# A change to a kernel

A Trainium2 kernel in Tile. Each change is traced through the code before it is run; then its result is given, and at the end why.

## The inputs

From the reference program:

~~~python
D_MODEL = 1024
BATCH = 1
SEQ = 1024
DEPTH = 1
DEC_BATCH = 8
DEC_SEQ = 1
PAST_LEN = 8192
PAGE_SIZE = 128
D_SSM = D_MODEL // 2
GROUP = 16
N_GROUPS = D_SSM // GROUP
P_STATE = 64
D_CONV = D_MODEL // 2
CONV_W = 31
D_FF = -(-8 * D_MODEL // (3 * 256)) * 256
D_IN = D_SSM + 2 * D_CONV + 2 * D_MODEL
DT_MIN = 1e-3
DT_MAX = 1e-1
EPS = 1e-6
kernel_name = "s5_conformer_gated_hybrid_step"
_first_inputs = setup_inputs
_narrow_inputs = setup_inputs
~~~

The reference program's inputs, by name, type and shape:

~~~text
x_prompt: float32 [1, 1024, 1024]
x_sample: float32 [8, 1, 1024]
state_ssm_re: float32 [1, 8, 32, 64]
state_ssm_im: float32 [1, 8, 32, 64]
state_conv: float32 [1, 8, 30, 512]
g_mix: float32 [1, 1024]
w_in: float32 [1, 1024, 3584]
ssm_a_re: float32 [1, 32, 64]
ssm_a_im: float32 [1, 32, 64]
ssm_log_dt: float32 [1, 32]
ssm_b_re: float32 [1, 32, 64, 16]
ssm_b_im: float32 [1, 32, 64, 16]
ssm_c_re: float32 [1, 32, 16, 64]
ssm_c_im: float32 [1, 32, 16, 64]
ssm_d: float32 [1, 512]
w_glu: float32 [1, 512, 2048]
conv_w: float32 [1, 31, 512]
conv_b: float32 [1, 512]
conv_ln_g: float32 [1, 512]
conv_ln_b: float32 [1, 512]
w_pw: float32 [1, 512, 1024]
w_out: float32 [1, 1024, 1024]
g_ffn: float32 [1, 1024]
w_ff_in: float32 [1, 1024, 5632]
w_ff_out: float32 [1, 2816, 1024]
g_final: float32 [1024]
~~~

## The kernel

This version passes the check below. Parts that the changes do not touch are left out, as marked.

~~~python
from contextlib import ExitStack
import concourse.bass as bass
import concourse.tile as tile
from concourse import mybir
from concourse.masks import make_identity
from concourse._compat import with_exitstack
F32 = mybir.dt.float32
F32R = mybir.dt.float32r
I32 = mybir.dt.int32
AF = mybir.ActivationFunctionType
ALU = mybir.AluOpType
MUL, ADD, SUB, MAXI, MINI = ALU.mult, ALU.add, ALU.subtract, ALU.max, ALU.min
P = 128
D = 1024
G = 32
NS = 64
TOK = 1032
MAGIC = 12582912.0
SIN_C = (-0.1666666716337204, 0.00833333283662796, -0.00019841086759697646,
         2.7536436846276047e-06, -2.4079518823327817e-08)
EXP_C = (1.0, 0.5, 0.1666666716337204, 0.04166635125875473, 0.008333282545208931,
         0.0013941391371190548, 0.0001990792661672458)
TWO_PI = (6.28125, 0.0019354820251464844, -1.7484555314695172e-07)
LN2 = (0.693145751953125, 1.428606765330187e-06)
PI = 3.1415927410125732
GELU_A = 1.5957691216057308
GELU_B = 0.07135481627159509
class S5:
    def __init__(self, tc, pool, ps, ins, ident, zi, zd):
        self.tc, self.nc, self.sp, self.ps = tc, tc.nc, pool, ps
        self.ident, self.zi, self.zd = ident, zi, zd
        self.tp = self.bp = None
        (self.sre, self.sim, self.a_re, self.a_im, self.log_dt, self.b_re, self.b_im,
         self.c_re, self.c_im, self.d) = ins
    def t(self, shape, name, tag=None, bufs=1, dt=F32):
        if name[0] == "~":
            return self.tp.tile(shape, dt, name=name[1:], tag=name[1:], bufs=bufs)
        return (self.sp if self.bp is None else self.bp).tile(shape, dt, name=name, tag=tag or name, bufs=bufs)
    def exp(self, out, x, n):
        V = self.nc.vector
# ... lines 41 to 55 left out
    def cmul(self, o_re, o_im, ar, ai, br, bi, shape):
        V = self.nc.vector
# ... lines 58 to 71 left out
    def load_a(self, dma):
        self.an = self.t([G, 2, 2, NS], "~an")
        self.ldt = self.t([P, G], "~ldt")
        dma.dma_start(self.ldt, self.log_dt[0:1, :].to_broadcast([P, G]))
        for i, a in enumerate((self.a_re, self.a_im)):
            dma.dma_start(self.an[:, i], a[0][:, None, :].to_broadcast([G, 2, NS]))
    def load_b(self, dma):
        self.cn = []
        for i, c in enumerate((self.c_re, self.c_im)):
            t = self.t([P, 4, 2, NS], "~cn", bufs=2)
            src = c[0].rearrange("(q g) c p -> (g c) q p", q=4)
            for r in range(2):
                dma.dma_start(t[:, :, r], src)
            self.cn.append(t)
        self.B = []
        for i, b in enumerate((self.b_re, self.b_im)):
            t = self.t([P, G, 16], f"B{i}")
            dma.dma_start(t[0:64], b[0].rearrange("g p c -> p g c"))
            dma.dma_start(t[64:128], t[0:64])
            self.B.append(t)
        self.dn = self.t([16, 512], "dn")
        dma.dma_start(self.dn, self.d[0:1, :].to_broadcast([16, 512]))
# ... lines 94 to 96 left out
    def prep(self):
        nc, V, A, T = self.nc, self.nc.vector, self.nc.scalar, self.nc.tensor
        ident = self.ident
        ps = self.ps.tile([P, 512], F32, name="pa", tag="ms")
# ... lines 101 to 104 left out
        are, aim = aa[:, 0], aa[:, 1]
# ... lines 106 to 147 left out
        pw = self.t([P, 2, 9, G], "pw")
        nc.gpsimd.memset(pw[:, 0, 0], 1.0)
        nc.gpsimd.memset(pw[:, 1, 0], 0.0)
        for k in range(4):
            for r in range(2):
# ... lines 153 to 175 left out
        for i in range(8):
            nc.gpsimd.tensor_copy(pr[:, :, i], pw[:, :, 7 - i])
        qq = self.t([P, 2, 8, G], "~qq")
        qb = [q2[:, r:r + 1].to_broadcast([P, 8, G]) for r in range(2)]
        self.cmul(qq[:, 0], qq[:, 1], pr[:, 0], pr[:, 1], qb[0], qb[1], [8, G])
        self.C1 = self.t([P, 8, G], "C1")
        self.C2 = self.t([P, 8, G], "C2")
        A.copy(self.C1[0:64], qq[0:64, 0])
        A.copy(self.C1[64:128], qq[64:128, 1])
        A.mul(self.C2[0:64], qq[0:64, 1], -1.0)
        A.copy(self.C2[64:128], qq[64:128, 0])
        self.D1 = self.t([P, 8, G], "D1")
        self.D2 = self.t([P, 8, G], "D2")
        A.copy(self.D1[0:64], pw[0:64, 0, 1:9])
        A.mul(self.D1[64:128], pw[64:128, 1, 1:9], -1.0)
        A.mul(self.D2[0:64], pw[0:64, 1, 1:9], -1.0)
        A.mul(self.D2[64:128], pw[64:128, 0, 1:9], -1.0)
        self.ei = self.t([P, 2, G], "ei")
        A.mul(self.ei[0:64, 0], pw[0:64, 1, 1], -1.0)
        A.copy(self.ei[64:128, 0], pw[64:128, 1, 1])
        ec = self.t([P, 2, 16, 16], "ec")
        es = self.t([P, 2, 16, 16], "es")
        self.ec, self.es = ec, es
        nc.gpsimd.memset(ec[:, :, :, 0:1], 1.0)
        nc.gpsimd.memset(es[:, :, :, 0:1], 0.0)
        tt = [self.t([P, 2, 16, 8], f"~dt{i}") for i in range(4)]
        cf = cs[:, :, 128:240].rearrange("p a (k g) -> p a k g", g=16)
        for k in range(4):
            w = 2 ** k
            if k < 3:
                cb, sb_ = (cf[:, r, k:k + 5:4][:, :, :, None].to_broadcast([P, 2, 16, w]) for r in range(2))
                es_ = slice(0, 2)
            else:
                cb, sb_ = (cf[:, r, k:k + 1][:, :, :, None].to_broadcast([P, 1, 16, w]) for r in range(2))
                es_ = slice(0, 1)
            lo, hi = slice(0, w), slice(w, 2 * w)
            ta, tb, tc_, td = (t[:, es_, :, 0:w] for t in tt)
            V.tensor_tensor(ta, ec[:, es_, :, lo], cb, MUL)
# ... lines 214 to 219 left out
        for i in range(2):
            ps = self.ps.tile([P, 512], F32, name="pc", tag="ms")
            for q_ in range(4):
                T.transpose(ps[:, q_ * P:(q_ + 1) * P], self.cn[i][:, q_].rearrange("p a s -> p (a s)"), ident)
            t = self.t([P, G, 16], f"CT{i}")
            A.copy(t.rearrange("p g c -> p (g c)"), ps)
            self.C.append(t)
        self.Cc = self.t([P, G, 16], "Cc")
        A.copy(self.Cc[0:64], self.C[0][0:64])
        A.mul(self.Cc[64:128], self.C[1][64:128], -1.0)
        V.tensor_tensor(self.dn.rearrange("p (g c) -> p g c", g=G),
                        self.dn.rearrange("p (g c) -> p g c", g=G),
                        ident[0:16, None, 0:16].to_broadcast([16, G, 16]), MUL)
        ps = self.ps.tile([P, 512], F32, name="ph", tag="ms")
# ... lines 234 to 237 left out
        self.h0 = self.t([P, 2, 8, G], "h0")
        A.copy(self.h0.rearrange("p r s g -> p (r s g)"), ps)
        self.xs = self.t([P, G, 8], "xs")
        self.hf = self.t([P, G], "hf")
    def coef(self, m):
        nc, V, A, T, SY = self.nc, self.nc.vector, self.nc.scalar, self.nc.tensor, self.nc.sync
        self.E, self.Q, self.cosi = [], [], []
        def build(out, s1, s2, k1, k2, gs):
            tmp = self.t([P, 4, 8, 16], "tmp", bufs=1)
            a = [s[:, gs, None, :].to_broadcast([P, 4, 8, 16]) for s in (s1, s2)]
            c = [k[:, :, gs].rearrange("p i g -> p g i")[:, :, :, None].to_broadcast([P, 4, 8, 16])
                 for k in (k1, k2)]
            V.tensor_tensor(out, a[0], c[0], MUL)
            V.tensor_tensor(tmp, a[1], c[1], MUL)
            V.tensor_tensor(out, out, tmp, ADD)
        pk = self.ps.tile([P, 512], F32, name="pk", tag="ms")
        for h in range(2):
            b = 2 * m + h
            gs = slice(4 * b, 4 * b + 4)
            W = self.t([P, 4, 8, 16], "W", bufs=1)
            build(W, self.B[0], self.B[1], self.C1, self.C2, gs)
            Wf = W.rearrange("p g i c -> p g (i c)")
            pe = self.ps.tile([P, 512], F32, name="pe", tag="ms")
            for g in range(4):
                T.transpose(pe[:, g * P:(g + 1) * P], Wf[:, g], self.ident)
                T.matmul(pk[:, 64 * h + g * 16:64 * h + (g + 1) * 16], Wf[:, g], self.Cc[:, 4 * b + g],
                         start=True, stop=False)
                T.matmul(pk[:, 64 * h + g * 16:64 * h + (g + 1) * 16], self.zd,
                         self.dn[:, (4 * b + g) * 16:(4 * b + g + 1) * 16], start=False, stop=True)
            E = self.t([P, 4, P], "E", bufs=2)
            A.copy(E.rearrange("p g s -> p (g s)"), pe)
            self.E.append(E)
        kv = self.t([P, 8, 16], "kv", bufs=1)
        A.copy(kv.rearrange("p g c -> p (g c)"), pk[:, :128])
        self.M = [self.t([P, 4, 8, 16], "M", bufs=3) for _ in range(2)]
        for h in range(2):
            nc.gpsimd.tensor_copy(self.M[h][:, :, 7], kv[:, 4 * h:4 * h + 4])
        for q in range(2):
            pm = self.ps.tile([P, 512], F32, name="pm", tag="ms")
            ks = range(4 * q, 4 * q + 4) if q == 0 else range(4, 7)
            for i, k in enumerate(ks):
                s = 7 - k
                T.matmul(pm[:, i * P:(i + 1) * P], self.zi[:, 16 * s:16 * s + P],
                         kv.rearrange("p g c -> p (g c)"), start=True, stop=True)
            n = len(ks)
            pv = pm[:, :n * P].rearrange("p (k g c) -> p g k c", k=n, g=8)
            for h in range(2):
                A.copy(self.M[h][:, :, 4 * q:4 * q + n], pv[:, 4 * h:4 * h + 4])
        pc = self.t([P, 3, 4, 8, 16], "pc", bufs=1)
        sl = slice(4 * m, 4 * m + 4)
        e1 = [e[:, 0, sl, None, :].to_broadcast([P, 4, 8, 16]) for e in (self.ec, self.es)]
        e2 = [e[:, 1, sl, 0:8][:, :, :, None].to_broadcast([P, 4, 8, 16]) for e in (self.ec, self.es)]
        V.tensor_tensor(pc[:, 0], e1[0], e2[0], MUL)
        V.tensor_tensor(pc[:, 2], e1[1], e2[1], MUL)
# ... lines 292 to 295 left out
        A.mul(pc[:, 2], pc[:, 1], -1.0)
        pv = pc.rearrange("p s (b i) x y -> p s b (i x y)", i=2)
        for h in range(2):
            b = 2 * m + h
            gs = slice(4 * b, 4 * b + 4)
            t = self.t([P, 2, 4, P], "cosi", bufs=2)
            for hi_ in range(2):
                d = t[:, :, 2 * hi_:2 * hi_ + 2].rearrange("p s i n -> p s (i n)")
                SY.dma_start(d[0:64], pv[64 * hi_:64 * hi_ + 64, 0:2, h])
                SY.dma_start(d[64:128], pv[64 * hi_:64 * hi_ + 64, 0:3:2, h])
            self.cosi.append(t)
            Q = self.t([P, 4, 8, 16], "Q", bufs=2)
            build(Q, self.C[0], self.C[1], self.D1, self.D2, gs)
            self.Q.append(Q)
    def batch(self, b, U, gy_dma):
        nc, V, A, T = self.nc, self.nc.vector, self.nc.scalar, self.nc.tensor
        gs = slice(4 * b, 4 * b + 4)
        h_ = b % 2
        E, Q = self.E[h_], self.Q[h_]
        M = self.M[h_]
        co, si = self.cosi[h_][:, 0], self.cosi[h_][:, 1]
        X = self.t([P, 4, P], "X", tag="XY", bufs=5)
        Y = self.t([P, 4, P], "Y", tag="XY", bufs=5)
        for h in range(2):
            px = self.ps.tile([P, 512], F32, name="px", tag="ms")
            for g in range(2):
                T.matmul(px[:, g * 136:g * 136 + 136], E[:, 2 * h + g], U[:, 2 * h + g, 0:136],
                         start=True, stop=True)
            pv = px[:, :272].rearrange("p (g n) -> p g n", g=2)
            A.copy(X[:, 2 * h:2 * h + 2], pv[:, :, 8:136])
            A.copy(self.xs[:, 4 * b + 2 * h:4 * b + 2 * h + 2], pv[:, :, 0:8])
        def swap(dst, src):
            nc.sync.dma_start(dst[0:64], src[64:128])
            nc.sync.dma_start(dst[64:128], src[0:64])
        swap(Y, X)
        V.tensor_tensor(X, X, co, MUL)
        V.tensor_tensor(Y, Y, si, MUL)
        V.tensor_tensor(X, X, Y, ADD)
        for g in range(4):
            r8 = self.mag[:, 3, 4 * b + g:4 * b + g + 1].to_broadcast([P, P])
            V.tensor_tensor_scan(Y[:, g], r8, X[:, g], 0.0, MUL, ADD)
        swap(X, Y)
        V.tensor_tensor(Y, Y, co, MUL)
        V.tensor_tensor(X, X, si, MUL)
        H = self.t([P, 4, 136], "H", bufs=2)
        nc.gpsimd.memset(H[:, :, 0:1], 0.0)
        V.tensor_tensor(H[:, :, 1:128], Y[:, :, 0:127], X[:, :, 0:127], SUB)
        V.tensor_tensor(self.hf[:, gs], Y[:, :, 127], X[:, :, 127], SUB)
        nc.gpsimd.tensor_copy(H[:, :, 128:136], self.h0[:, 0, :, gs].rearrange("p s g -> p g s"))
        gy = self.t([P, 4, 136], "gy", bufs=2)
        Mf = M.rearrange("p g k c -> p g (k c)")
        Qf = Q.rearrange("p g k c -> p g (k c)")
        for h in range(2):
            py = self.ps.tile([P, 512], F32, name="py", tag="ms")
            for g in range(2):
                o = py[:, g * 136:g * 136 + 136]
                T.matmul(o, Qf[:, 2 * h + g], H[:, 2 * h + g], start=True, stop=False)
                T.matmul(o, Mf[:, 2 * h + g], U[:, 2 * h + g, 8:144], start=False, stop=True)
            o = py[:, :272]
            z = gy[:, 2 * h:2 * h + 2].rearrange("p g n -> p (g n)")
            A.activation(z, o, AF.Square)
            V.scalar_tensor_tensor(z, z, GELU_A / GELU_B, o, ADD, MUL)
            A.activation(z, z, AF.Sigmoid, scale=GELU_B)
            V.tensor_tensor(z, z, o, MUL)
        gy_dma(b, gy)
    def finish(self, rep, imp, res, ims):
        nc, V, A, T = self.nc, self.nc.vector, self.nc.scalar, self.nc.tensor
        ps = self.ps.tile([P, 512], F32, name="pf", tag="ms")
        T.transpose(ps[:G, :P], self.hf, self.ident)
        fo = self.t([G, P], "fo", tag="XY", bufs=5)
        A.copy(fo, ps[:G, :P])
        nc.sync.dma_start(rep[0, 0], fo[:, 0:64])
        nc.sync.dma_start(imp[0, 0], fo[:, 64:128])
        hn = self.t([P, 8, G], "hn", tag="XY", bufs=5)
        h2 = self.t([P, 8, G], "h2", tag="XY", bufs=5)
        V.tensor_tensor(hn, self.h0[:, 0], self.pw[:, 0, 1:2].to_broadcast([P, 8, G]), MUL)
        V.tensor_tensor(h2, self.h0[:, 1], self.ei[:, 0:1].to_broadcast([P, 8, G]), MUL)
        V.tensor_tensor(hn, hn, h2, ADD)
        V.tensor_tensor(hn, hn, self.xs.rearrange("p g s -> p s g"), ADD)
        ps = self.ps.tile([P, 512], F32, name="pf2", tag="ms")
        hv = hn.rearrange("p s g -> p (s g)")
        for q_ in range(2):
            T.transpose(ps[:, q_ * P:(q_ + 1) * P], hv[:, q_ * P:(q_ + 1) * P], self.ident)
        so = self.t([P, 2, P], "so", tag="XY", bufs=5)
        A.copy(so.rearrange("p q n -> p (q n)"), ps[:, :256])
        nc.sync.dma_start(res[0].rearrange("(q s) g p -> (s g) q p", q=2), so[:, :, 0:64])
        nc.sync.dma_start(ims[0].rearrange("(q s) g p -> (s g) q p", q=2), so[:, :, 64:128])
EPS = 1e-6
CH = 344
DFF = 2816
CW = 31
@with_exitstack
def hybrid_step(ctx: ExitStack, tc: tile.TileContext, x_prompt, x_sample, state_ssm_re, state_ssm_im,
                state_conv, g_mix, w_in, ssm_a_re, ssm_a_im, ssm_log_dt, ssm_b_re, ssm_b_im,
                ssm_c_re, ssm_c_im, ssm_d, w_glu, conv_w, conv_b, conv_ln_g, conv_ln_b, w_pw, w_out,
                g_ffn, w_ff_in, w_ff_out, g_final,
                y_p, y_s, re_p, im_p, conv_p, re_s, im_s, conv_s):
    nc = tc.nc
    V, A, T, GP, SY = nc.vector, nc.scalar, nc.tensor, nc.gpsimd, nc.sync
    w_in, w_glu, w_pw, w_out = w_in[0], w_glu[0], w_pw[0], w_out[0]
    w_ff_in, w_ff_out = w_ff_in[0], w_ff_out[0]
    xk = x_prompt[0].rearrange("(j k) d -> k j d", k=8)
    yk = y_p[0].rearrange("(j k) d -> k j d", k=8)
    xsm, ysm = x_sample[:, 0, :], y_s[:, 0, :]
    cp = ctx.enter_context(tc.tile_pool(name="cp", bufs=1))
    wp = ctx.enter_context(tc.tile_pool(name="wp", bufs=2))
    pa = ctx.enter_context(tc.tile_pool(name="pa", bufs=NA))
    mm = ctx.enter_context(tc.tile_pool(name="mm", bufs=2, space=bass.MemoryType.PSUM))
    ms = ctx.enter_context(tc.tile_pool(name="ms", bufs=2, space=bass.MemoryType.PSUM))
    dp = ctx.enter_context(tc.tile_pool(name="dp", bufs=1, space=bass.MemoryType.DRAM))
    ud = dp.tile([512, TOK], F32, name="ud")
    gd = dp.tile([P, G, P], F32, name="gd")
    gds = dp.tile([512, 8], F32, name="gds")
    uid = [0]
    def nm(s):
        uid[0] += 1
        return f"{s}_{uid[0]}"
    def sa(name, shape=(P, TOK), dt=F32):
        return pa.tile(list(shape), dt, name=nm(name), tag="a")
    def sb(name, shape=(P, TOK), dt=F32, tag="b"):
        return pb.tile(list(shape), dt, name=nm(name), tag=tag, bufs=NBT[tag])
    def hp():
        return tc.high_priority(offset=HPO)
    def c3(ap):
        return ap.rearrange("p (c n) -> p c n", c=3)
    def wload(src, r0, kt, c0, pool=None):
        with hp():
            raw = wp.tile([P, kt, P], F32, name=nm("wr"), tag="wr")
            SY.dma_start(raw, src[r0:r0 + kt * P, c0:c0 + P].rearrange("(t p) m -> p t m", p=P))
            hi = wp.tile([P, kt, P], F32R, name=nm("wh"), tag="wh")
            lo = wp.tile([P, kt, P], F32R, name=nm("wl"), tag="wl")
            A.copy(hi, raw)
            V.tensor_tensor(lo, raw, hi.bitcast(F32), SUB)
        return hi, lo
    def mpsum():
        return mm.tile([P, 3, 512], F32, name=nm("mm"), tag="mm")
    def mtile(w, acts, first=True, last=True, pt=None, chunks=(0, 1, 2)):
        hi, lo = w
        n = len(acts)
        for k in range(n):
            ah, al = acts[k]
            for i, (ww, aa) in enumerate(((hi, ah), (hi, al), (lo, ah))):
                for c in chunks:
                    T.matmul(pt[:, c, :CH], ww[:, k], aa[:, c * CH:(c + 1) * CH],
                             start=(k == 0 and i == 0), stop=(k == n - 1 and i == 2))
    def lin(src, c0, acts, r0=0):
        w = wload(src, r0, len(acts), c0)
        pt = mpsum()
        mtile(w, acts, pt=pt)
        return pt[:, :, :CH]
    def split(src, hi, lo, g=None):
        if g is None:
            A.copy(hi, src)
            V.tensor_tensor(lo, src, hi.bitcast(F32), SUB)
        else:
            A.mul(hi, src, g)
            V.scalar_tensor_tensor(lo, src, g, hi.bitcast(F32), MUL, SUB)
    def rsqrt(ss, n, scale, r=P):
        v = cp.tile([P, 9], F32, name=nm("rv"), tag="rv", bufs=2)[:r, :n]
        y = cp.tile([P, 9], I32, name=nm("ry"), tag="ry", bufs=3)[:r, :n]
        t = cp.tile([P, 9], F32, name=nm("rt"), tag="rt", bufs=2)[:r, :n]
# ... lines 457 to 459 left out
        for _ in range(3):
# ... lines 461 to 465 left out
    ident = cp.tile([P, P], F32, name="ident")
    make_identity(nc, ident)
    ones = cp.tile([P, P], F32, name="ones")
    GP.memset(ones, 1.0)
    e5, e5t, est = ExitStack(), ExitStack(), ExitStack()
    sp = e5.enter_context(tc.tile_pool(name="s5p", bufs=1))
    tp = e5t.enter_context(tc.tile_pool(name="s5t", bufs=1))
    px = est.enter_context(tc.tile_pool(name="px", bufs=7))
    groups = ((0, 1, 2), (3, 4, 5), (6, 7, 8))
    xt = [None] * 9
    def load_x(k):
        xt[k] = px.tile([P, D], F32, name=nm("xt"), tag="xt")
        if k < 8:
            SY.dma_start(xt[k], xk[k])
        else:
            SY.dma_start(xt[k][0:8], xsm)
    for k in groups[0]:
        load_x(k)
    gv = cp.tile([28, P], F32, name="gv")
    for r0, src, n in ((0, g_mix, 8), (8, g_ffn, 8), (16, conv_b, 4), (20, conv_ln_g, 4), (24, conv_ln_b, 4)):
        A.dma_start(gv[r0:r0 + n], src[0].rearrange("(r p) -> r p", p=P))
    w01 = [wload(w_in, 0, 8, P * m) for m in range(2)]
    for gr in groups[1:]:
        for k in gr:
            load_x(k)
    pt = ms.tile([P, 512], F32, name="pgv", tag="ms")
    T.transpose(pt[:, :28], gv, ident[:28, :28])
    gt = cp.tile([P, 28], F32, name="gt")
    V.tensor_copy(gt, pt[:, :28])
    gmx, gff, cbt, lng, lnb = (gt[:, a:b] for a, b in ((0, 8), (8, 16), (16, 20), (20, 24), (24, 28)))
    xn = [(sa("xh", dt=F32R), sa("xl", dt=F32R)) for _ in range(8)]
    def norm_group(gr):
        n = len(gr)
        ss = cp.tile([P, 3], F32, name=nm("ss"), tag="ss", bufs=2)
        if 8 in gr:
            GP.memset(ss, 1.0)
        junk = sa("junk", (P, D))
        for i, k in enumerate(gr):
            r = P if k < 8 else 8
# ... lines 505 to 511 left out
        for kt in range(8):
            pt = ms.tile([P, 512], F32, name=nm("ptr"), tag="ms")
            for i, k in enumerate(gr):
                r = P if k < 8 else 8
                T.transpose(pt[:, i * P:i * P + r], xt[k][:r, kt * P:(kt + 1) * P], ident[:r, :r])
            h, l = xn[kt]
            split(pt[:, :w], h[:, c0:c0 + w], l[:, c0:c0 + w], gmx[:, kt:kt + 1])
    def u_out(m, z):
        ut = sa("ut")
        with hp():
            A.copy(c3(ut), z)
        GP.dma_start(ud[m * P:(m + 1) * P], ut)
    up = [mpsum() for _ in range(2)]
    for c, gr in enumerate(groups):
        norm_group(gr)
        for m in range(2):
            mtile(w01[m], xn, pt=up[m], chunks=(c,))
    for m in range(2):
        u_out(m, up[m][:, :, :CH])
    for m in range(2, 4):
        u_out(m, lin(w_in, m * P, xn))
    zi = cp.tile([P, 240], F32, name="zi")
    GP.memset(zi, 0.0)
    GP.tensor_copy(zi[:, :P], ident)
    zd = cp.tile([16, P], F32, name="zd")
    GP.memset(zd, 0.0)
    GP.tensor_copy(zd[:, 112:128], ident[0:16, 0:16])
    est.close()
    s5 = S5(tc, sp, ms, (state_ssm_re, state_ssm_im, ssm_a_re, ssm_a_im, ssm_log_dt, ssm_b_re, ssm_b_im,
                         ssm_c_re, ssm_c_im, ssm_d), ident, zi, zd)
    s5.tp = tp
    s5.load_a(GP)
    s5.load_b(GP)
    s5.prep()
    e5t.close()
    bp = ctx.enter_context(ExitStack())
    s5.bp = bp.enter_context(tc.tile_pool(name="s5b", bufs=1, reuse_waits="tile"))
    def gy_dma(b, gy):
        SY.dma_start(gd[:, 4 * b:4 * b + 4], gy[:, :, 0:128])
        SY.dma_start(gds[64 * b:64 * b + 64].rearrange("(g c) s -> c g s", g=4), gy[0:16, :, 128:136])
    for m in range(4):
        U = s5.bp.tile([P, 8, 144], F32, name=nm("U"), tag="U", bufs=2)
        GP.memset(U[:, :, 0:8], 0.0)
        GP.memset(U[:, :, 136:144], 0.0)
        um = ud[m * P:(m + 1) * P]
        for k in range(8):
            SY.dma_start(U[16 * k:16 * k + 16, :, 8:136],
                         um[:, P * k:P * k + P].rearrange("(g c) j -> c g j", g=8))
        SY.dma_start(U[112:128, :, 0:8], um[:, D:].rearrange("(g c) s -> c g s", g=8))
        SY.dma_start(U[0:16, :, 136:144], um[:, D:].rearrange("(g c) s -> c g s", g=8))
        s5.coef(m)
        for h in range(2):
            s5.batch(2 * m + h, U[:, 4 * h:4 * h + 4], gy_dma)
    s5.finish(re_p, im_p, re_s, im_s)
    bp.close()
    e5.close()
    cc = []
    for m in range(4):
        z = lin(w_in, 1024 + m * P, xn)
        sg = sa("sg")
        with hp():
            A.activation(c3(sg), z, AF.Sigmoid)
        z = lin(w_in, 512 + m * P, xn)
        c = sa("c")
        with hp():
            V.tensor_tensor(c3(c), z, c3(sg), MUL)
        cc.append(c)
    pb = ctx.enter_context(tc.tile_pool(name="pb", bufs=1, reuse_waits="tile"))
    gy = []
    for m in range(4):
        t = sb("gyt")
        for g in range(8):
            SY.dma_start(t[16 * g:16 * g + 16, :D].rearrange("c (k j) -> c k j", k=8),
                         gd[:, 8 * m + g].rearrange("(k c) j -> c k j", k=8))
        SY.dma_start(t[:, D:], gds[m * P:(m + 1) * P])
        h, l = sb("gyh", dt=F32R, tag="gy"), sb("gyl", dt=F32R, tag="gy")
        split(t, h, l)
        gy.append((h, l))
    cwn = cp.tile([CW, 512], F32, name="cwn")
    A.dma_start(cwn, conv_w[0])
    pt = ms.tile([P, 512], F32, name="pcw", tag="ms")
    for m in range(4):
        T.transpose(pt[:, m * CW:(m + 1) * CW], cwn[:, m * P:(m + 1) * P], ident[:CW, :CW])
    cw = cp.tile([P, 4, CW], F32, name="cw")
    A.copy(cw.rearrange("p m i -> p (m i)"), pt[:, :4 * CW])
    scn = sb("scn", (120, 2, 512), tag="mg")
    A.dma_start(scn, state_conv[0].rearrange("(q s) i c -> (s i) q c", q=2))
    A.dma_start(conv_s[0][:, 0:CW - 2], state_conv[0][:, 1:CW - 1])
    ncv = ms.tile([P, 512], F32, name="ncv", tag="ms")
    for m in range(4):
        tq = sb("tq", (P, 40), tag="mg")
        A.copy(tq[:, :32].rearrange("p (j k) -> p k j", j=4),
               cc[m][:, :D].rearrange("p (k j) -> p k j", k=8)[:, :, 124:128])
        A.copy(tq[:, 32:40], cc[m][:, D:])
        T.transpose(ncv[:40, m * P:(m + 1) * P], tq, ident)
    nco = sb("nco", (40, 512), tag="mg")
    A.copy(nco, ncv[:40])
    SY.dma_start(conv_p[0, 0], nco[2:32])
    SY.dma_start(conv_s[0][:, CW - 2], nco[32:40])
    acc = []
    for m in range(4):
        c = cc[m]
        a = sb("acc")
        cv = c[:, :D].rearrange("p (k j) -> p k j", k=8)
        av = a[:, :D].rearrange("p (k j) -> p k j", k=8)
# ... lines 617 to 625 left out
        pt = ms.tile([P, 512], F32, name=nm("psc"), tag="ms")
        for q in range(2):
            T.transpose(pt[:, q * 120:(q + 1) * 120], scn[:, q, m * P:(m + 1) * P], ident[:120, :120])
        pr = cp.tile([P, 8, CW - 1], F32, name=nm("pr"), tag="pr", bufs=1)
        rd = cp.tile([P, 8], F32, name=nm("rd"), tag="rd", bufs=2)
# ... lines 631 to 634 left out
        V.tensor_scalar(a[:, D:], rd, cbt[:, m:m + 1], None, ADD)
        acc.append(a)
    def stat_rstd(ssq, scale, rb):
        pt = ms.tile([P, 512], F32, name=nm("pst"), tag="ms")
        for k in range(9):
            r = P if k < 8 else 8
            T.matmul(pt[:r, k:k + 1], ssq[:, k * P:k * P + r], ones[:, 0:1], start=True, stop=True)
        st = cp.tile([P, 9], F32, name=nm("st"), tag="st", bufs=2)
        GP.memset(st[:, 8:9], 1.0)
        V.tensor_copy(st[:, 0:8], pt[:, 0:8])
        V.tensor_copy(st[0:8, 8:9], pt[0:8, 8:9])
        f = rsqrt(st, 9, scale)
        for q in range(3):
            pt = ms.tile([P, 512], F32, name=nm("prb"), tag="ms")
            ks = range(4 * q, min(4 * q + 4, 9))
            for k in ks:
                r = P if k < 8 else 8
                dg = cp.tile([P, P], F32, name=nm("dg"), tag="dg", bufs=2)
                V.tensor_scalar(dg[:r, :r], ident[:r, :r], f[:r, k:k + 1], None, MUL)
                T.matmul(pt[:, (k - 4 * q) * P:(k - 4 * q) * P + r], ones[:r, :], dg[:r, :r],
                         start=True, stop=True)
            w = 512 if q < 2 else 8
            A.copy(rb[:, 512 * q:512 * q + w], pt[:, :w])
        return rb
    s = sa("lns")
    V.tensor_tensor(s, acc[0], acc[1], ADD)
    V.tensor_tensor(s, s, acc[2], ADD)
    V.tensor_tensor(s, s, acc[3], ADD)
    mu = sa("mu")
    for c in range(3):
        pt = ms.tile([P, 512], F32, name=nm("pmu"), tag="ms")
        T.matmul(pt[:, :CH], ones, s[:, c * CH:(c + 1) * CH], start=True, stop=True)
        A.mul(mu[:, c * CH:(c + 1) * CH], pt[:, :CH], 1.0 / 512)
    sq = sa("lnq")
    for m in range(4):
        V.tensor_tensor(acc[m], acc[m], mu, SUB)
        if m == 0:
            A.activation(sq, acc[m], AF.Square)
        else:
            A.activation(s, acc[m], AF.Square)
            V.tensor_tensor(sq, sq, s, ADD)
    rb = stat_rstd(sq, 1.0 / 512, sa("rb"))
    ch = []
    for m in range(4):
        a = acc[m]
        V.scalar_tensor_tensor(a, a, lng[:, m:m + 1], rb, MUL, MUL)
        sg = sa("csg")
        A.activation(sg, a, AF.Sigmoid, bias=lnb[:, m:m + 1])
        V.scalar_tensor_tensor(a, a, lnb[:, m:m + 1], sg, ADD, MUL)
        h, l = sb("cah", dt=F32R, tag="gy"), sb("cal", dt=F32R, tag="gy")
        split(a, h, l)
        ch.append((h, l))
    mg = []
    for m in range(8):
        z = lin(w_in, 1536 + m * P, xn)
        t = sb("mg", tag="mg")
        with hp():
            A.activation(c3(t), z, AF.Sigmoid)
        z = lin(w_glu, D + m * P, gy)
        sg = sa("ysg")
        with hp():
            A.activation(c3(sg), z, AF.Sigmoid)
            V.tensor_tensor(t, t, sg, MUL)
        z = lin(w_glu, m * P, gy)
        with hp():
            V.tensor_tensor(c3(t), z, c3(t), MUL)
        mg.append(t)
    gb = {}
    def gate_b(m):
        z = lin(w_in, 2560 + m * P, xn)
        gb[m] = sb("gb")
        with hp():
            A.activation(c3(gb[m]), z, AF.Sigmoid)
    mh = []
    def pw(m):
        z = lin(w_pw, m * P, ch)
        with hp():
            V.tensor_tensor(c3(gb[m]), z, c3(gb[m]), MUL)
        V.tensor_tensor(mg[m], mg[m], gb[m], ADD)
        h, l = sa("mh", dt=F32R), sa("ml", dt=F32R)
        split(mg[m], h, l)
        mh.append((h, l))
    for m in range(4):
        gate_b(m)
# ... lines 719 to 723 left out
    x1, xg = [], []
    sq = sb("ssq")
    for m in range(8):
        with hp():
            xc = wp.tile([P, 8, P], F32, name=nm("xc"), tag="wr")
            SY.dma_start(xc, x_prompt[0][:, m * P:(m + 1) * P].rearrange("(j k) d -> j k d", k=8))
        xcs = cp.tile([8, P], F32, name=nm("xcs"), tag="xcs", bufs=2)
        SY.dma_start(xcs, xsm[:, m * P:(m + 1) * P])
        xT = sb("xT")
        for q in range(3):
            pt = ms.tile([P, 512], F32, name=nm("pxt"), tag="ms")
            if q < 2:
                for i in range(4):
                    T.transpose(pt[:, i * P:(i + 1) * P], xc[:, 4 * q + i], ident)
                A.copy(xT[:, 512 * q:512 * q + 512], pt)
            else:
                T.transpose(pt[:, :8], xcs, ident[:8, :8])
                A.copy(xT[:, D:], pt[:, :8])
        z = lin(w_out, m * P, mh)
        x = sb("x1", tag="mg")
        with hp():
            V.tensor_tensor(c3(x), z, c3(xT), ADD)
        x1.append(x)
        if m == 0:
            A.activation(sq, x, AF.Square)
        else:
            A.activation(xT, x, AF.Square)
            V.tensor_tensor(sq, sq, xT, ADD)
        h, l = sb("xgh", dt=F32R, tag="gy"), sa("xgl", dt=F32R)
        split(x, h, l, gff[:, m:m + 1])
        xg.append((h, l))
    rb = stat_rstd(sq, 1.0 / D, sb("rb"))
    def ff_in(n):
        z = lin(w_ff_in, n * P, xg)
        g1, s1 = sb("g1"), sb("s1")
        with hp():
            V.tensor_tensor(c3(g1), z, c3(rb), MUL)
        A.activation(s1, g1, AF.Sigmoid)
        V.tensor_tensor(g1, g1, s1, MUL)
        z = lin(w_ff_in, DFF + n * P, xg)
        with hp():
            V.tensor_tensor(c3(s1), z, c3(rb), MUL)
        V.tensor_tensor(g1, g1, s1, MUL)
        h, l = sa("fh", dt=F32R), sa("fl", dt=F32R)
# ... lines 768 to 772 left out
    for b in range(len(blocks)):
        nxt = []
        last = b == len(blocks) - 1
        if not last:
# ... lines 777 to 779 left out
            for m in range(8):
                z = lin(w_ff_out, m * P, hid, r0=starts[b] * P)
                with hp():
                    V.tensor_tensor(c3(x1[m]), z, c3(x1[m]), ADD)
            nxt += [ff_in(starts[b + 1] + i) for i in range(len(nxt), blocks[b + 1])]
            hid = nxt
    gf = wp.tile([P, D], F32, name="gf", tag="wr")
# ... lines 787 to 789 left out
    for m in range(8):
        raw = wp.tile([P, nb, P], F32, name=nm("wr"), tag="wr")
        SY.dma_start(raw, w_ff_out[starts[-1] * P:, m * P:(m + 1) * P].rearrange("(t p) m -> p t m", p=P))
        if m % 2 == 0:
            hh, ll = sa("wlh", (P, 2, nb, P), F32R), sb("wll", (P, 2, nb, P), F32R)
        h, l = hh[:, m % 2], ll[:, m % 2]
        A.copy(h, raw)
        V.tensor_tensor(l, raw, h.bitcast(F32), SUB)
        wl.append((h, l))
    for gr in groups:
        c0 = gr[0] * P
        w = sum(P if k < 8 else 8 for k in gr)
        for m in range(8):
            pt = ms.tile([P, 512], F32, name=nm("pfo"), tag="ms")
            for k in range(nb):
                for i, (a, b) in enumerate(((0, 0), (0, 1), (1, 0))):
                    T.matmul(pt[:, :w], wl[m][a][:, k], hid[k][b][:, c0:c0 + w],
                             start=(k == 0 and i == 0), stop=(k == nb - 1 and i == 2))
            with hp():
                V.tensor_tensor(x1[m][:, c0:c0 + w], pt[:, :w], x1[m][:, c0:c0 + w], ADD)
        for k in gr:
            r = P if k < 8 else 8
            pt = mpsum()
            for m in range(8):
                T.transpose(pt[:r, m // 4, (m % 4) * P:(m % 4 + 1) * P], x1[m][:, k * P:k * P + r], ident)
            yo = sb("yo", (P, D))
            ss = cp.tile([P, 3], F32, name=nm("ss"), tag="ss", bufs=2)
            A.activation(yo[:r].rearrange("p (a b) -> p a b", a=2), pt[:r, 0:2], AF.Square,
# ... lines 818 to 822 left out
NA = 21
NBT = {"gy": 8, "mg": 8, "b": 6}
HPO = 3000
FBLK = [5, 5, 5, 4, 3]
_INS = ['x_prompt', 'x_sample', 'state_ssm_re', 'state_ssm_im', 'state_conv', 'g_mix', 'w_in', 'ssm_a_re',
        'ssm_a_im', 'ssm_log_dt', 'ssm_b_re', 'ssm_b_im', 'ssm_c_re', 'ssm_c_im', 'ssm_d', 'w_glu', 'conv_w',
        'conv_b', 'conv_ln_g', 'conv_ln_b', 'w_pw', 'w_out', 'g_ffn', 'w_ff_in', 'w_ff_out', 'g_final']
_OUTS = [(1, 1024, 1024), (8, 1, 1024), (1, 1, 32, 64), (1, 1, 32, 64), (1, 1, 30, 512),
         (1, 8, 32, 64), (1, 8, 32, 64), (1, 8, 30, 512)]
def kernel(**inputs):
    import numpy as _np
    import concourse.bacc as _bacc
    from concourse.bass_utils import run_bass_kernel_spmd as _run
    nc = _bacc.Bacc("TRN2", target_bir_lowering=False, num_devices=1)
    arrays, args = {}, []
    for name in _INS:
        a = _np.ascontiguousarray(inputs[name])
        arrays[f"in_{name}_dram"] = a
        args.append(nc.dram_tensor(f"in_{name}_dram", a.shape, mybir.dt.from_np(a.dtype), kind="ExternalInput").ap())
    for i, shape in enumerate(_OUTS):
        args.append(nc.dram_tensor(f"out_{i}_dram", shape, F32, kind="ExternalOutput").ap())
    with tile.TileContext(nc) as tc:
        hybrid_step(tc, *args)
    r = _run(nc, [arrays], core_ids=[0])
    return tuple(r.results[0][f"out_{i}_dram"] for i in range(len(_OUTS)))
~~~

## The check

Each version is built for the chip and then run in the instruction-level simulator with its race detector on. The run must end, and the outputs must be finite and agree with the reference within bounds. A version can fail by a data race, a semaphore race, a deadlock, NaN or inf, wrong values, a read of memory that it has not written, or a refusal by the build. The simulator fills memory that was never written with NaN and refuses most reads of bytes that still belong to an earlier tile. Tile gives a tile its slot at its first write; tiles of one tag take their slots in the order in which the code first writes them, while other ready work may be reordered; a deadlock over slots is found when the kernel is built.

## Change 1, to the kernel above

~~~diff
--- before.py
+++ after.py
@@ -30,6 +30,7 @@
         self.tc, self.nc, self.sp, self.ps = tc, tc.nc, pool, ps
         self.ident, self.zi, self.zd = ident, zi, zd
         self.tp = self.bp = None
+        self.E, self.M, self.Q, self.cosi, self.st = {}, {}, {}, {}, {}
         (self.sre, self.sim, self.a_re, self.a_im, self.log_dt, self.b_re, self.b_im,
          self.c_re, self.c_im, self.d) = ins
     def t(self, shape, name, tag=None, bufs=1, dt=F32):
@@ -241,7 +242,6 @@
         self.hf = self.t([P, G], "hf")
     def coef(self, m):
         nc, V, A, T, SY = self.nc, self.nc.vector, self.nc.scalar, self.nc.tensor, self.nc.sync
-        self.E, self.Q, self.cosi = [], [], []
         def build(out, s1, s2, k1, k2, gs):
             tmp = self.t([P, 4, 8, 16], "tmp", bufs=1)
             a = [s[:, gs, None, :].to_broadcast([P, 4, 8, 16]) for s in (s1, s2)]
@@ -266,12 +266,13 @@
                          self.dn[:, (4 * b + g) * 16:(4 * b + g + 1) * 16], start=False, stop=True)
             E = self.t([P, 4, P], "E", bufs=2)
             A.copy(E.rearrange("p g s -> p (g s)"), pe)
-            self.E.append(E)
+            self.E[b] = E
         kv = self.t([P, 8, 16], "kv", bufs=1)
         A.copy(kv.rearrange("p g c -> p (g c)"), pk[:, :128])
-        self.M = [self.t([P, 4, 8, 16], "M", bufs=3) for _ in range(2)]
+        M = [self.t([P, 4, 8, 16], "M", bufs=3) for _ in range(2)]
         for h in range(2):
-            nc.gpsimd.tensor_copy(self.M[h][:, :, 7], kv[:, 4 * h:4 * h + 4])
+            self.M[2 * m + h] = M[h]
+            nc.gpsimd.tensor_copy(M[h][:, :, 7], kv[:, 4 * h:4 * h + 4])
         for q in range(2):
             pm = self.ps.tile([P, 512], F32, name="pm", tag="ms")
             ks = range(4 * q, 4 * q + 4) if q == 0 else range(4, 7)
@@ -282,7 +283,7 @@
             n = len(ks)
             pv = pm[:, :n * P].rearrange("p (k g c) -> p g k c", k=n, g=8)
             for h in range(2):
-                A.copy(self.M[h][:, :, 4 * q:4 * q + n], pv[:, 4 * h:4 * h + 4])
+                A.copy(M[h][:, :, 4 * q:4 * q + n], pv[:, 4 * h:4 * h + 4])
         pc = self.t([P, 3, 4, 8, 16], "pc", bufs=1)
         sl = slice(4 * m, 4 * m + 4)
         e1 = [e[:, 0, sl, None, :].to_broadcast([P, 4, 8, 16]) for e in (self.ec, self.es)]
@@ -303,19 +304,19 @@
                 d = t[:, :, 2 * hi_:2 * hi_ + 2].rearrange("p s i n -> p s (i n)")
                 SY.dma_start(d[0:64], pv[64 * hi_:64 * hi_ + 64, 0:2, h])
                 SY.dma_start(d[64:128], pv[64 * hi_:64 * hi_ + 64, 0:3:2, h])
-            self.cosi.append(t)
+            self.cosi[b] = t
             Q = self.t([P, 4, 8, 16], "Q", bufs=2)
             build(Q, self.C[0], self.C[1], self.D1, self.D2, gs)
-            self.Q.append(Q)
-    def batch(self, b, U, gy_dma):
-        nc, V, A, T = self.nc, self.nc.vector, self.nc.scalar, self.nc.tensor
-        gs = slice(4 * b, 4 * b + 4)
-        h_ = b % 2
-        E, Q = self.E[h_], self.Q[h_]
-        M = self.M[h_]
-        co, si = self.cosi[h_][:, 0], self.cosi[h_][:, 1]
-        X = self.t([P, 4, P], "X", tag="XY", bufs=5)
-        Y = self.t([P, 4, P], "Y", tag="XY", bufs=5)
+            self.Q[b] = Q
+    def swap(self, dst, src):
+        self.nc.sync.dma_start(dst[0:64], src[64:128])
+        self.nc.sync.dma_start(dst[64:128], src[0:64])
+    def s1(self, b, U):
+        A, T = self.nc.scalar, self.nc.tensor
+        E = self.E.pop(b)
+        X = self.t([P, 4, P], "X", tag="XY", bufs=6)
+        Y = self.t([P, 4, P], "Y", tag="XY", bufs=6)
+        self.st[b] = (X, Y, U)
         for h in range(2):
             px = self.ps.tile([P, 512], F32, name="px", tag="ms")
             for g in range(2):
@@ -324,17 +325,25 @@
             pv = px[:, :272].rearrange("p (g n) -> p g n", g=2)
             A.copy(X[:, 2 * h:2 * h + 2], pv[:, :, 8:136])
             A.copy(self.xs[:, 4 * b + 2 * h:4 * b + 2 * h + 2], pv[:, :, 0:8])
-        def swap(dst, src):
-            nc.sync.dma_start(dst[0:64], src[64:128])
-            nc.sync.dma_start(dst[64:128], src[0:64])
-        swap(Y, X)
+        self.swap(Y, X)
+    def s2(self, b):
+        V = self.nc.vector
+        X, Y, _ = self.st[b]
+        co, si = self.cosi[b][:, 0], self.cosi[b][:, 1]
         V.tensor_tensor(X, X, co, MUL)
         V.tensor_tensor(Y, Y, si, MUL)
         V.tensor_tensor(X, X, Y, ADD)
         for g in range(4):
             r8 = self.mag[:, 3, 4 * b + g:4 * b + g + 1].to_broadcast([P, P])
             V.tensor_tensor_scan(Y[:, g], r8, X[:, g], 0.0, MUL, ADD)
-        swap(X, Y)
+        self.swap(X, Y)
+    def s3(self, b, gy_dma):
+        nc, V, A, T = self.nc, self.nc.vector, self.nc.scalar, self.nc.tensor
+        gs = slice(4 * b, 4 * b + 4)
+        X, Y, U = self.st.pop(b)
+        cosi = self.cosi.pop(b)
+        co, si = cosi[:, 0], cosi[:, 1]
+        M, Q = self.M.pop(b), self.Q.pop(b)
         V.tensor_tensor(Y, Y, co, MUL)
         V.tensor_tensor(X, X, si, MUL)
         H = self.t([P, 4, 136], "H", bufs=2)
@@ -362,12 +371,12 @@
         nc, V, A, T = self.nc, self.nc.vector, self.nc.scalar, self.nc.tensor
         ps = self.ps.tile([P, 512], F32, name="pf", tag="ms")
         T.transpose(ps[:G, :P], self.hf, self.ident)
-        fo = self.t([G, P], "fo", tag="XY", bufs=5)
+        fo = self.t([G, P], "fo", tag="XY", bufs=6)
         A.copy(fo, ps[:G, :P])
         nc.sync.dma_start(rep[0, 0], fo[:, 0:64])
         nc.sync.dma_start(imp[0, 0], fo[:, 64:128])
-        hn = self.t([P, 8, G], "hn", tag="XY", bufs=5)
-        h2 = self.t([P, 8, G], "h2", tag="XY", bufs=5)
+        hn = self.t([P, 8, G], "hn", tag="XY", bufs=6)
+        h2 = self.t([P, 8, G], "h2", tag="XY", bufs=6)
         V.tensor_tensor(hn, self.h0[:, 0], self.pw[:, 0, 1:2].to_broadcast([P, 8, G]), MUL)
         V.tensor_tensor(h2, self.h0[:, 1], self.ei[:, 0:1].to_broadcast([P, 8, G]), MUL)
         V.tensor_tensor(hn, hn, h2, ADD)
@@ -376,7 +385,7 @@
         hv = hn.rearrange("p s g -> p (s g)")
         for q_ in range(2):
             T.transpose(ps[:, q_ * P:(q_ + 1) * P], hv[:, q_ * P:(q_ + 1) * P], self.ident)
-        so = self.t([P, 2, P], "so", tag="XY", bufs=5)
+        so = self.t([P, 2, P], "so", tag="XY", bufs=6)
         A.copy(so.rearrange("p q n -> p (q n)"), ps[:, :256])
         nc.sync.dma_start(res[0].rearrange("(q s) g p -> (s g) q p", q=2), so[:, :, 0:64])
         nc.sync.dma_start(ims[0].rearrange("(q s) g p -> (s g) q p", q=2), so[:, :, 64:128])
@@ -549,7 +558,7 @@
     def gy_dma(b, gy):
         SY.dma_start(gd[:, 4 * b:4 * b + 4], gy[:, :, 0:128])
         SY.dma_start(gds[64 * b:64 * b + 64].rearrange("(g c) s -> c g s", g=4), gy[0:16, :, 128:136])
-    for m in range(4):
+    def load_u(m):
         U = s5.bp.tile([P, 8, 144], F32, name=nm("U"), tag="U", bufs=2)
         GP.memset(U[:, :, 0:8], 0.0)
         GP.memset(U[:, :, 136:144], 0.0)
@@ -559,9 +568,20 @@
                          um[:, P * k:P * k + P].rearrange("(g c) j -> c g j", g=8))
         SY.dma_start(U[112:128, :, 0:8], um[:, D:].rearrange("(g c) s -> c g s", g=8))
         SY.dma_start(U[0:16, :, 136:144], um[:, D:].rearrange("(g c) s -> c g s", g=8))
-        s5.coef(m)
-        for h in range(2):
-            s5.batch(2 * m + h, U[:, 4 * h:4 * h + 4], gy_dma)
+        return U
+    s5.coef(0)
+    U = None
+    for t in range(10):
+        if t < 8:
+            if t % 2 == 0:
+                U = load_u(t // 2)
+            s5.s1(t, U[:, 4 * (t % 2):4 * (t % 2) + 4])
+        if 1 <= t < 9:
+            s5.s2(t - 1)
+        if t >= 2:
+            s5.s3(t - 2, gy_dma)
+        if t % 2 == 1 and t < 7:
+            s5.coef(t // 2 + 1)
     s5.finish(re_p, im_p, re_s, im_s)
     bp.close()
     e5.close()
@@ -587,6 +607,21 @@
         h, l = sb("gyh", dt=F32R, tag="gy"), sb("gyl", dt=F32R, tag="gy")
         split(t, h, l)
         gy.append((h, l))
+    mg = []
+    for m in range(8):
+        z = lin(w_in, 1536 + m * P, xn)
+        t = sb("mg", tag="mg")
+        with hp():
+            A.activation(c3(t), z, AF.Sigmoid)
+        z = lin(w_glu, D + m * P, gy)
+        sg = sa("ysg")
+        with hp():
+            A.activation(c3(sg), z, AF.Sigmoid)
+            V.tensor_tensor(t, t, sg, MUL)
+        z = lin(w_glu, m * P, gy)
+        with hp():
+            V.tensor_tensor(c3(t), z, c3(t), MUL)
+        mg.append(t)
     cwn = cp.tile([CW, 512], F32, name="cwn")
     A.dma_start(cwn, conv_w[0])
     pt = ms.tile([P, 512], F32, name="pcw", tag="ms")
@@ -684,21 +719,6 @@
         h, l = sb("cah", dt=F32R, tag="gy"), sb("cal", dt=F32R, tag="gy")
         split(a, h, l)
         ch.append((h, l))
-    mg = []
-    for m in range(8):
-        z = lin(w_in, 1536 + m * P, xn)
-        t = sb("mg", tag="mg")
-        with hp():
-            A.activation(c3(t), z, AF.Sigmoid)
-        z = lin(w_glu, D + m * P, gy)
-        sg = sa("ysg")
-        with hp():
-            A.activation(c3(sg), z, AF.Sigmoid)
-            V.tensor_tensor(t, t, sg, MUL)
-        z = lin(w_glu, m * P, gy)
-        with hp():
-            V.tensor_tensor(c3(t), z, c3(t), MUL)
-        mg.append(t)
     gb = {}
     def gate_b(m):
         z = lin(w_in, 2560 + m * P, xn)
~~~

### Trace

1. The hunks in order.
 - `__init__`: adds dicts `E, M, Q, cosi, st`.
 - `coef`: drops the list reset; stores E, M, Q and cosi by batch number. Tags E 2, M 3, Q 2, cosi 2 and kv 1 keep their counts.
 - `batch` becomes `swap`, `s1`, `s2`, `s3`; tag XY goes from 5 to 6.
 - `finish`: `fo`, `hn`, `h2`, `so` follow with bufs=6.
 - Main loop: `load_u` returns U (tag U, 2 slots); ten trips run s1(t), s2(t-1), s3(t-2), and coef(t//2+1) on t = 1, 3, 5.
 - The `mg` loop over w_in and w_glu moves from after `ch` to directly after `gy`, ahead of `cwn`, `scn`, `tq` and `nco`. Tags mg (8), a (21), gy (8), wr/wh/wl and PSUM mm (2).

2. Names and dict keys. coef(0) fills keys 0, 1. s1(0) pops E[0], s1(1) pops E[1]. coef(1) on t=1 fills 2, 3, before s1(2) on t=2. coef(3) on t=5 fills 6, 7; s1(6) is on t=6. s2 reads `cosi[b]` without popping; s3 pops it. The last s3 is on t=9 with b=7. Each key is filled once before its pop. U in `st[b]` is the slice given to s1, so s3(1) still names U of m=0 after `U = load_u(1)` rebinds the name on t=2. No key or slice is missing.

3. XY slots. Each s1 takes two. On t=2 the tiles of batches 0, 1, 2 are live: six of six. On t=3, X and Y of batch 3 take the slots of batch 0, whose last readers are in s3(0) on t=2, printed earlier. Middle trip t=5: batches 3, 4, 5 live, batch 2 retired on t=4. `fo`, `hn`, `h2` and `so` come after s3(7). The swaps cross partition halves by DMA between ordinary tiles, which Tile tracks. XY holds.

4. U and E. U0 is last read by s3(1) on t=3; U2 is first written on t=4. E2 and E3 on t=1 need E0 and E1, whose readers are s1(0) and s1(1), both printed before coef(1). These two tags close.

5. cosi and Q. On t=1, coef(1) writes cosi2 while cosi0 and cosi1 are live; cosi0 is released in s3(0), printed on t=2. Does s3(0) stand behind anything that waits for cosi2 or Q2? The writers are SP DMAs and VectorE builds; other ready work may be reordered past a blocked writer, so this count alone does not form a cycle. The PSUM side decides, in the next step.

6. M, with 3 slots. coef(0) takes slots for M0 and M1. coef(1) on t=1 writes M2 (third slot) and then M3, a fourth tile. M3 must wait for M0, whose last reader is `T.matmul(o, Mf[:, 2 * h + g], U[...]...)` in s3(0), on t=2. Before the change, batch(0) and batch(1) both preceded coef(1), so M0 and M1 were retired by then. Is the wait harmless if s3(0) is scheduled ahead?
 s3(0) writes `py` with tag "ms", a PSUM pool of 2 slots. The printed order of first writes in that tag on t=1 and t=2 is: px, px (s1(1)), pk, pe, pe, pm, pm (coef(1)), px, px (s1(2)), py, py (s3(0)).
 pk is last read by the copy to kv, so it frees. Each pe is freed by its copy to E. pm for q=0 is read by `A.copy(M[h][:, :, 4 * q:4 * q + n], pv[...])` for h=0 and h=1; h=1 writes M3, which has no slot. The same holds for pm of q=1. So both ms slots are held by the two pm tiles until M3 gets a slot.
 M3 needs M0 released; M0 needs the py matmuls of s3(0); py needs an ms slot, and stands behind px of s1(2) as well. First writes within one tag follow the code's order, so py cannot be placed ahead of pm. The chain M3 -> M0 -> py -> ms slot -> pm -> M3 is closed. It does not depend on timing.

7. Would it repeat on other trips? On t=3, s3(1) precedes coef(2), but M2 and M3 are live and M4, M5 make four again; M5 would wait for s3(2) on t=4. The same cycle is laid out again, as on t=5.

8. The moved `mg` loop. `NBT = {"gy": 8, "mg": 8, "b": 6}` is unchanged. The loop now first-writes eight tiles of tag mg, filling all eight slots. Each is read again in `pw`: `V.tensor_tensor(mg[m], mg[m], gb[m], ADD)` and `split(mg[m], h, l)`.
 After it comes `scn = sb("scn", (120, 2, 512), tag="mg")`, the ninth tile of the tag, with its first write by `A.dma_start(scn, ...)`. It needs mg[0] released, hence pw(0). pw(0) runs `lin(w_pw, m * P, ch)`; ch is split from `acc`; the statistics over `acc` go through `pmu`, tag "ms". Before `pmu` in that tag comes `psc`, first written by `T.transpose(..., scn[:, q, m * P:(m + 1) * P], ...)`. So ch needs pmu, pmu stands behind psc, and psc needs scn. Lines 631 to 634 between psc and `rd` are left out, but the slot order already links them. Chain: scn -> mg[0] release -> pw(0) -> ch -> pmu -> psc -> scn. In the old place `scn`, `tq` and `nco` were first written before the mg loop and could retire. A second cycle, also independent of timing.

9. Other inputs of the moved loop. `gy` pairs are written by `split` just above, and `xn` is written long before. gy tag: eight tiles, then `cah` and `cal` reuse slots whose readers are the moved w_glu matmuls, now earlier; that order suits. Tag a: each `ysg` is read in its own trip and retires. The w_glu products still use z in PSUM as one VectorE input beside an SBUF operand, which the Trainium skill's PSUM page allows (at most one PSUM input).

10. Operands in s1, s2 and s3 are the old instructions under new names; GpSimd still copies only SBUF data (kv, h0), in line with the same page's rule that it cannot reach PSUM. Space: XY grows by one [P, 4, P] float32 tile, 2 KiB per partition; the total cannot be formed from the printed lines.

11. Weighing. Names, U, E and XY close. Two cycles over slots do not: M3 against M0 through the two ms slots, and scn against the eight mg tiles. Each follows from fixed slot counts and the order of first writes, so each is certain on every schedule; the M cycle is met first. No instruction before them fails on the printed lines. The forecast is a deadlock over slots, found when the kernel is built.

Verdict before the run: it deadlocks (chance of passing: 3 in 100).

### Result

The version deadlocked.

~~~text
DeadlockException: Deadlock detected!
Tile xcs_427_5534 (needed by I-5535, InstDMACopy from kernel.py::751) is waiting for a slot of tag 'xcs' of pool 'cp' (bufs=2); all of that tag's slots are held by xcs_401_5321, xcs_414_5427.
Tile U_87_1371 (needed by I-1372, InstMemset from kernel.py::563) is waiting for a slot of tag 'U' of pool 's5b' (bufs=2); all of that tag's slots are held by U_85_1030, U_86_1168.
Tile H_1409 (needed by I-1410, InstMemset from kernel.py::350) is waiting for a slot of tag 'H' (without tag= or offset=, a tile's tag is its name) of pool 's5b' (bufs=2); all of that tag's slots are held by H_1206, H_1257.
Tile Q_1153 (needed by I-1155, InstTensorTensor from kernel.py::250) is waiting for a slot of tag 'Q' (without tag= or offset=, a tile's tag is its name) of pool 's5b' (bufs=2); all of that tag's slots are held by Q_1015, Q_1025.
Tile M_1124 (needed by I-1126, InstTensorCopy from kernel.py::275) is waiting for a slot of tag 'M' (without tag= or offset=, a tile's tag is its name) of pool 's5b' (bufs=3); all of that tag's slots are held by M_1123, M_985, M_986.
Tile tmp_1164 (needed by I-1166, InstTensorTensor from kernel.py::251) is waiting for a slot of tag 'tmp' (without tag= or offset=, a tile's tag is its name) of pool 's5b' (bufs=1); all of that tag's slots are held by tmp_1154.
Tile W_1304 (needed by I-1306, InstTensorTensor from kernel.py::250) is waiting for a slot of tag 'W' (without tag= or offset=, a tile's tag is its name) of pool 's5b' (bufs=1); all of that tag's slots are held by W_1284.
Tile px_1183 (needed by I-1184, InstMatmult from kernel.py::323) is waiting for a slot of tag 'ms' of pool 'ms' (bufs=2); all of that tag's slots are held by pm_1127, pm_1134.
Tile pc_1546 (needed by I-1547, InstTensorTensor from kernel.py::291) is waiting for a slot of tag 'pc' (without tag= or offset=, a tile's tag is its name) of pool 's5b' (bufs=1); all of that tag's slots are held by pc_1343.
[cut]
~~~

## Trying a fix

Step 6 found it: M_1124 waits while M_1123, M_985 and M_986 fill three slots, and pm_1127 and pm_1134 block px_1183 and the py tiles behind it. Step 8 names the second cycle, scn behind mg; the printed message is cut and does not show it. Both need mending.

~~~diff
--- before.py
+++ after.py
@@ -270,19 +270,5 @@
         kv = self.t([P, 8, 16], "kv", bufs=1)
         A.copy(kv.rearrange("p g c -> p (g c)"), pk[:, :128])
-        M = [self.t([P, 4, 8, 16], "M", bufs=3) for _ in range(2)]
-        for h in range(2):
-            self.M[2 * m + h] = M[h]
-            nc.gpsimd.tensor_copy(M[h][:, :, 7], kv[:, 4 * h:4 * h + 4])
-        for q in range(2):
-            pm = self.ps.tile([P, 512], F32, name="pm", tag="ms")
-            ks = range(4 * q, 4 * q + 4) if q == 0 else range(4, 7)
-            for i, k in enumerate(ks):
-                s = 7 - k
-                T.matmul(pm[:, i * P:(i + 1) * P], self.zi[:, 16 * s:16 * s + P],
-                         kv.rearrange("p g c -> p (g c)"), start=True, stop=True)
-            n = len(ks)
-            pv = pm[:, :n * P].rearrange("p (k g c) -> p g k c", k=n, g=8)
-            for h in range(2):
-                A.copy(M[h][:, :, 4 * q:4 * q + n], pv[:, 4 * h:4 * h + 4])
+        self.kv = kv
         pc = self.t([P, 3, 4, 8, 16], "pc", bufs=1)
         sl = slice(4 * m, 4 * m + 4)
@@ -309,4 +295,22 @@
             build(Q, self.C[0], self.C[1], self.D1, self.D2, gs)
             self.Q[b] = Q
+    def coef_m(self, m):
+        nc, A, T = self.nc, self.nc.scalar, self.nc.tensor
+        kv = self.kv
+        M = [self.t([P, 4, 8, 16], "M", bufs=3) for _ in range(2)]
+        for h in range(2):
+            self.M[2 * m + h] = M[h]
+            nc.gpsimd.tensor_copy(M[h][:, :, 7], kv[:, 4 * h:4 * h + 4])
+        for q in range(2):
+            pm = self.ps.tile([P, 512], F32, name="pm", tag="ms")
+            ks = range(4 * q, 4 * q + 4) if q == 0 else range(4, 7)
+            for i, k in enumerate(ks):
+                s = 7 - k
+                T.matmul(pm[:, i * P:(i + 1) * P], self.zi[:, 16 * s:16 * s + P],
+                         kv.rearrange("p g c -> p (g c)"), start=True, stop=True)
+            n = len(ks)
+            pv = pm[:, :n * P].rearrange("p (k g c) -> p g k c", k=n, g=8)
+            for h in range(2):
+                A.copy(M[h][:, :, 4 * q:4 * q + n], pv[:, 4 * h:4 * h + 4])
     def swap(self, dst, src):
         self.nc.sync.dma_start(dst[0:64], src[64:128])
@@ -581,4 +585,6 @@
         if t >= 2:
             s5.s3(t - 2, gy_dma)
+        if t % 2 == 1 and t < 8:
+            s5.coef_m(t // 2)
         if t % 2 == 1 and t < 7:
             s5.coef(t // 2 + 1)
@@ -630,15 +636,15 @@
     cw = cp.tile([P, 4, CW], F32, name="cw")
     A.copy(cw.rearrange("p m i -> p (m i)"), pt[:, :4 * CW])
-    scn = sb("scn", (120, 2, 512), tag="mg")
+    scn = sb("scn", (120, 2, 512))
     A.dma_start(scn, state_conv[0].rearrange("(q s) i c -> (s i) q c", q=2))
     A.dma_start(conv_s[0][:, 0:CW - 2], state_conv[0][:, 1:CW - 1])
     ncv = ms.tile([P, 512], F32, name="ncv", tag="ms")
     for m in range(4):
-        tq = sb("tq", (P, 40), tag="mg")
+        tq = sb("tq", (P, 40))
         A.copy(tq[:, :32].rearrange("p (j k) -> p k j", j=4),
                cc[m][:, :D].rearrange("p (k j) -> p k j", k=8)[:, :, 124:128])
         A.copy(tq[:, 32:40], cc[m][:, D:])
         T.transpose(ncv[:40, m * P:(m + 1) * P], tq, ident)
-    nco = sb("nco", (40, 512), tag="mg")
+    nco = sb("nco", (40, 512))
     A.copy(nco, ncv[:40])
     SY.dma_start(conv_p[0, 0], nco[2:32])
~~~

The M pair is now written after the last batch of the preceding pair has passed s3, so three slots suffice, and kv keeps its one slot until then. In tag b, scn and four acc tiles take five of six slots, while mg keeps eight for the gates. No patched line adds space, but the sixth XY slot already makes SBUF tight. Q and cosi wait for s3 without a cycle; left-out allocations are the remaining risk. Chance of passing: 77 in 100.

The patched version passed the check.

The run confirms that the patched version builds and passes; it was not run on a chip. The patch cures the fault, but it gives up writing the M pair inside `coef`: those copies now follow `s3`, two trips later from the second pair on. A fourth M slot is the other place, space permitting. "already makes SBUF tight" is a guess, since left-out lines hold allocations. The hunks for `coef_m` and tag b were not tested alone.

## Why change 1 failed

The deciding rule, stated in the check, is that tiles of one tag are first written in code order, so the reader that would free M0 cannot take a PSUM slot ahead of tiles printed before it. In the old loop, `batch(0)` and `batch(1)` both preceded `coef(1)`, and that order protected the same three M slots. For `scn` the same rule holds, and its early place had protected it.

On a chip. The build stops while the instructions are being ordered, so no program exists and nothing reaches a chip.

The trace in hindsight. One detail of step 6 is false: it gives the first writes of `coef(1)` in tag "ms" as pk, pe, pe, but `T.transpose(pe[...], ...)` stands before the first `T.matmul(pk[...], ...)`, so the order is pe, pk, pe. Both pm tiles still come after these three, so the cycle stands. Step 6 decided it, and step 7's recount also holds. Step 5's doubt over Q is settled by the patched version, which keeps two slots each for Q and cosi.

Step 8's second cycle holds by the code, but no run tested it alone: the printed message does not show it, and the patched version removes both cycles at once. It does not need the left-out lines 631 to 634, which stand after the `rd` tile call: `psc` reads `scn`, and `pmu` takes its slot after `psc`.

To carry over. When a loop is turned into a staged pipeline, count the tiles of each tag that are live when the next producer writes, and check whether the reader that frees the oldest one needs, in any pool, a slot that is held by or queued behind a tile waiting for that producer. When a block moves, recount any tag it shares with tiles now first written after it.
